# A change to a kernel

A Trainium2 kernel in raw Bass. Each change is traced through the code before it is run; then its result is given, and at the end why.

## The inputs

From the reference program:

~~~python
D_MODEL = 1024
BATCH = 1
SEQ = 512
DEPTH = 1
CHUNK = 64
EPS = 1e-6
FFN_DIM = 2816
GLA_HEADS = 4
GLA_DK = D_MODEL // 2
GLA_DV = D_MODEL
GLA_HK = GLA_DK // GLA_HEADS
GLA_HV = GLA_DV // GLA_HEADS
GLA_GK_RANK = 16
GLA_GATE_NORM = 16.0
SSM_D_INNER = 2 * D_MODEL
SSM_HEADDIM = 64
SSM_HEADS = SSM_D_INNER // SSM_HEADDIM
SSM_GROUPS = 8
SSM_HPG = SSM_HEADS // SSM_GROUPS
SSM_DSTATE = 128
SSM_CONV = 4
SSM_CONV_DIM = SSM_D_INNER + 2 * SSM_GROUPS * SSM_DSTATE
ATT_HEADS = 16
ATT_HD = D_MODEL // ATT_HEADS
ATT_W = ATT_HEADS * ATT_HD
ATT_LEFT_CHUNKS = 8
ATT_MAX_REL = 256
N_BRANCH = 3
IN_SIZES = (GLA_DK, GLA_DK, GLA_DV, GLA_DV, GLA_GK_RANK, SSM_D_INNER, SSM_CONV_DIM, SSM_HEADS, ATT_W, ATT_W, ATT_W, N_BRANCH * D_MODEL)
N_IN = sum(IN_SIZES)
kernel_name = 'hybrid_gla_ssd_chunkattn_macaron'
F32 = jnp.float32
~~~

The reference program's inputs, by name, type and shape:

~~~text
x: float32 [1, 512, 1024]
ffn1_norm: float32 [1, 1024]
ffn1_w_gate: float32 [1, 1024, 2816]
ffn1_w_up: float32 [1, 1024, 2816]
ffn1_w_down: float32 [1, 2816, 1024]
mix_norm: float32 [1, 1024]
w_in: float32 [1, 1024, 15408]
gla_w_gk: float32 [1, 16, 512]
gla_b_gk: float32 [1, 512]
gla_norm: float32 [1, 256]
ssm_conv_w: float32 [1, 4, 4096]
ssm_conv_b: float32 [1, 4096]
ssm_dt_bias: float32 [1, 32]
ssm_A_log: float32 [1, 32]
ssm_D: float32 [1, 32]
ssm_norm: float32 [1, 2048]
attn_rel_bias: float32 [1, 513, 16]
gate_bias: float32 [1, 3072]
w_branch_gla: float32 [1, 1024, 1024]
w_branch_ssm: float32 [1, 2048, 1024]
w_branch_attn: float32 [1, 1024, 1024]
w_out: float32 [1, 1024, 1024]
ffn2_norm: float32 [1, 1024]
ffn2_w_gate: float32 [1, 1024, 2816]
ffn2_w_up: float32 [1, 1024, 2816]
ffn2_w_down: float32 [1, 2816, 1024]
final_norm: float32 [1024]
~~~

## The kernel

This version passes the check below. Parts that the changes do not touch are left out, as marked.

~~~python
from contextlib import ExitStack
import numpy as np
import concourse.bass as bass
from concourse import mybir
F32 = mybir.dt.float32
F32R = mybir.dt.float32r
ALU = mybir.AluOpType
ACT = mybir.ActivationFunctionType
P = 128
T = 512
D = 1024
KT = D // P
FFN = 2816
FT = FFN // P
TT = T // P
CH = 64
NCH = T // CH
HG = 4
NG = 8
HPG = 4
HS = NG * HPG
NQ = 4
EPS = 1e-6
GLA_SCALE = 128 ** -0.5
GATE_NORM = 16.0
ATT_SCALE = 64 ** -0.5
# ... lines 27 to 32 stand in the diff
N_SSM = N_SMALL + 1
N_MERGE1 = N_SSM + 6 * NG
N_GLA = N_MERGE1 + 3 * KT
N_ATT = N_GLA + 6 * HG
N_MERGE2 = N_ATT + 6 * NQ
N_OUT = N_MERGE2 + 4 * KT
N_FFN2 = N_OUT + KT
N_DOWN2 = N_FFN2 + 2 * FT
N_SLABS = N_DOWN2 + 3 * KT
DOWN_K = ((0, 8), (8, 15), (15, 22))
W_SSM = 1
W_MERGE1 = W_SSM + 6 * NG
W_GLA = W_MERGE1 + 2 * KT
W_ATT = W_GLA + 6 * HG
W_MERGE2 = W_ATT + 6 * NQ
MERGE2_HEAD = ((0, 0), (0, 1), (0, 2), (1, 0), (1, 1), (1, 2), (0, 3), (1, 3))
C_N1, C_NM, C_N2, C_NF, C_GN, C_GB, C_GATE, C_CONV, C_GRP = 0, 8, 16, 24, 32, 34, 38, 64, 224
C_ALOG = C_GRP + 6 * NG
# ... lines 51 to 95 left out
def after(name, r, j=0):
    return PER[name] * (r + 1) + j + 1
def last(name, r):
    return PER[name] * (r + 1) + PER[name] if not isinstance(r, int) or r >= 0 else PER[name]
def build(nc, a, out):
    ctx = ExitStack()
    with ctx:
        def sb(name, shape, dt=F32, stack=None):
            return (stack or ctx).enter_context(nc.sbuf_tensor(name, shape, dt))
        h = sb("h", [P, KT, T])
        UH = sb("UH", [P, KT, T], F32R)
        UL = sb("UL", [P, KT, T], F32R)
        RAW = sb("RAW", [P, RING, SLAB])
        WH = sb("WH", [P, RING, SLAB], F32R)
        WL = sb("WL", [P, RING, SLAB], F32R)
        cst = sb("cst", [P, NCST])
        half_gate_bias = sb("half_gate_bias", [P, 3 * KT])
        ident = sb("ident", [P, P])
        ones = sb("ones", [P, P])
        after_s = sb("after_s", [P, P])
# ... lines 116 to 122 stand in the diff
        gconv = sb("gconv", [P, 20])
        ggrp = sb("ggrp", [P, 6])
        gsc = sb("gsc", [P, 24, HPG])
# ... lines 126 to 132 stand in the diff
        acc_pool = sb("acc_pool", [P, T], F32, r)
        sq_pool = sb("sq_pool", [P, T], F32, r)
        sq = sb("sq", [P, 2, T], F32, r)
        diag = sb("diag", [P, TT, P], F32, r)
        HH = sb("HH", [P, FT, T], F32R, r)
        HL = sb("HL", [P, FT, T], F32R, r)
        hid = sb("hid", [P, RING, T], F32, r)
        r.close()
        r = ExitStack()
        SH = sb("SH", [P, 2 * NG, T], F32R, r)
        SL = sb("SL", [P, 2 * NG, T], F32R, r)
        w = ExitStack()
        XT = sb("XT", [P, 2, T], F32, w)
        BT = sb("BT", [P, T], F32, w)
        CT = sb("CT", [P, T], F32, w)
        CV = sb("CV", [P, 2, T], F32, w)
        TH = sb("TH", [P, 2, T], F32, w)
        ZS = sb("ZS", [P, TT, 256], F32, w)
        prep = ExitStack()
        dtv = sb("dtv", [P, T], F32, prep)
# ... lines 153 to 217 left out
        G = ctx.enter_context(nc.psum_tensor("G", [P, 3, T], F32))
        I01 = ctx.enter_context(nc.psum_tensor("I01", [P, 2 * T], F32))
        I2 = ctx.enter_context(nc.psum_tensor("I2", [P, T], F32))
        I34 = ctx.enter_context(nc.psum_tensor("I34", [P, 2 * T], F32))
        sems = {}
        def sem(name):
            sems[name] = ctx.enter_context(nc.semaphore(name))
            return sems[name]
        slab_landed = [sem(f"slab_landed{s}") for s in range(RING)]
        split_hi, split_lo, slab_done = sem("split_hi"), sem("split_lo"), sem("slab_done")
        g_free = [sem(f"g_free{s}") for s in range(3)]
        gate_scaled, gate_ready, gate_rms, hid_ready, hh_ready, hl_ready = (
            sem("gate_scaled"), sem("gate_ready"), sem("gate_rms"), sem("hid_ready"), sem("hh_ready"), sem("hl_ready"))
        h_updated, squared, acc_updated = sem("h_updated"), sem("squared"), sem("acc_updated")
        acc_clear = sem("acc_clear")
        norm_sums, norm_var, norm_rstd, norm_diag, norm_bc = (
            sem("norm_sums"), sem("norm_var"), sem("norm_rstd"), sem("norm_diag"), sem("norm_bc"))
# ... lines 235 to 241 stand in the diff
        dt_act, dt_dve, dt_pe, dt_pool = sem("dt_act"), sem("dt_dve"), sem("dt_pe"), sem("dt_pool")
        gk_act, gk_dve, gk_pe, gk_pool = sem("gk_act"), sem("gk_dve"), sem("gk_pe"), sem("gk_pool")
        bias_landed = [sem(f"bias_landed{s}") for s in range(2)]
        bias_masked = sem("bias_masked")
        taps, pool_squared = sem("taps"), sem("pool_squared")
        for group in ROUND.values():
            for name in group:
                sem(name)
        def inc(ins, name):
            return ins.then_inc(sems[name], 1)
        HID0, GATE0, RES0 = 2, 1, 2
        def update(c):
            bank, k = c % 2, c // 2 % 2
            return (I01, I34)[c // 4][:, bank * T + k * 256:bank * T + (k + 1) * 256]
        def bc(ap, n):
            return ap.unsqueeze(len(ap.shape)).to_broadcast(list(ap.shape) + [n])
        def over_tiles(ap):
            return ap.unsqueeze(1).to_broadcast([P, TT, HS])
        block = ctx.enter_context(nc.Block())
        @block.sync
        def _(sp):
            slabs = a["slabs"]
            def load(n):
                sp.dma_start(RAW[:, n.slot:n.slot + 1, :],
                             slabs[bass.ds(n.value, 1)].rearrange("s p c -> p s c")
                             ).then_inc(slab_landed[n.slot], 16)
            load(At(0))
            sp.dma_start(cst[:], a["cst"]).then_inc(cst_landed, 16)
            for s in range(KT // 2):
# ... lines 271 to 277 stand in the diff
                    sp.wait_ge(split_lo, n.value - (RING - 1))
                    load(n)
            for n in range(N_SLABS // RING * RING, N_SLABS):
                sp.wait_ge(split_lo, n - (RING - 1))
                load(At(n))
        @block.gpsimd
        def _(pool):
            for name, k in ROUND["gpsimd"].items():
                pool.sem_inc(sems[name], k)
            step = [0]
            def link(ins):
                step[0] += 1
                ins.then_inc(consts, 1)
# ... lines 291 to 296 stand in the diff
            link(nc.gpsimd.affine_select(out=after_s[:], in_=ones[:], compare_op=ALU.is_gt, fill=0.0, base=0,
                                         pattern=[[-1, P]], channel_multiplier=1))
            link(nc.gpsimd.memset(after_s[CH:P, 0:CH], 0.0))
            link(nc.gpsimd.affine_select(out=upto_t[:], in_=ones[:], compare_op=ALU.is_ge, fill=0.0, base=0,
                                         pattern=[[1, P]], channel_multiplier=-1))
            link(nc.gpsimd.memset(upto_t[0:CH, CH:P], 0.0))
            link(nc.gpsimd.tensor_copy(causal[0:CH, :], upto_t[0:CH, 0:CH]))
            link(nc.gpsimd.tensor_copy(causal[CH:P, :], upto_t[CH:P, CH:P]))
            assert step[0] == N_CONSTS
            def norm(k):
                pool.wait_ge(norm_var, k + 1)
                nc.gpsimd.tensor_tensor(rstd4[:], var4[:], minus_half[:], ALU.pow).then_inc(norm_rstd, 1)
            def ssm(g):
                pool.wait_ge(sems["xte_ready"], after("xte_ready", g))
                pool.wait_ge(sems["group_norm"], after("group_norm", g))
                d = ggrp[:, 2:6].unsqueeze(1).unsqueeze(3).to_broadcast([P, TT, HPG, CH])
                x4 = XD[:].rearrange("p j (r c) -> p j r c", r=HPG)
                inc(nc.gpsimd.tensor_tensor(x4, x4, d, ALU.mult), "xd_ready")
# ... lines 315 to 319 left out
            def ffn(f):
                def tile(ft, t):
                    pool.wait_ge(gate_ready, FT * f + ft + 1)
                    nc.gpsimd.tensor_tensor(hid[:, t, :], hid[:, t, :], rms[:], ALU.mult).then_inc(gate_rms, 1)
# ... lines 324 to 327 left out
            def dt_softplus():
                step = [0]
                def link(ins):
                    step[0] += 1
                    ins.then_inc(dt_pool, 1)
                    pool.wait_ge(dt_pool, step[0])
# ... lines 334 to 338 left out
                link(g.tensor_tensor(z, e, z, ALU.mult))
                link(g.tensor_tensor(z2, z, z, ALU.mult))
                link(g.tensor_scalar(s, z2, 1.0 / 17, 1.0 / 15, ALU.mult, ALU.add))
                for odd in (13, 11, 9, 7, 5, 3):
                    link(g.tensor_tensor(s, s, z2, ALU.mult))
                    link(g.tensor_scalar(s, s, 1.0 / odd, None, ALU.add))
                link(g.tensor_tensor(s, s, z2, ALU.mult))
                link(g.tensor_scalar(s, s, 2.0, 2.0, ALU.mult, ALU.add))
                link(g.tensor_tensor(s, s, z, ALU.mult))
                link(g.tensor_scalar(low, v, 0.0, None, ALU.max))
                link(g.tensor_tensor(dt, s, low, ALU.add))
                pool.wait_ge(dt_act, 2)
                link(g.tensor_scalar(s, dt, -1.0, None, ALU.mult))
                link(g.tensor_tensor(SC[:, 0:4, :], s.rearrange("p (j h) -> p j h", h=HS), over_tiles(minus_a[:]),
                                     ALU.mult))
                assert step[0] == DA_READY, step
            for m in range(POOL_SQUARES):
                pool.wait_ge(x_landed[m // 2], 16)
                if m:
                    pool.wait_ge(pool_squared, 2 * m - 1)
                dst = sq_pool if m else acc_pool
                nc.gpsimd.tensor_tensor(dst[:], h[:, m, :], h[:, m, :], ALU.mult).then_inc(pool_squared, 1)
                if m:
# ... lines 362 to 367 stand in the diff
                pool.wait_ge(uh_ready, 16 + m + 1)
                nc.gpsimd.tensor_tensor(UL[:, m, :], ut[:, m % 3, :], UH[:, m, :].bitcast(F32),
                                        ALU.subtract).then_inc(ul_ready, 1)
            dt_softplus()
            with pool.Fori(0, NG) as i:
                ssm(i)
            pool.wait_ge(sems["ssm_lo"], last("ssm_lo", NG - 1))
            nc.gpsimd.memset(RM[:], 1.0).then_inc(gk_pool, 1)
            pool.wait_ge(gk_pool, 1)
            nc.gpsimd.memset(RM[:].rearrange("p (c t) -> p c t", t=CH)[:, :, 0:1], 0.0).then_inc(gk_pool, 1)
            for hd in range(HG - 1):
                gla(hd)
            k_last = At(W_GLA + 6 * (HG - 1) + 3)
            pool.wait_ge(g_free[k_last.slot], k_last.read)
            for s in range(2):
                nc.gpsimd.memset(bias[0:CH, s, T - CH:T], MASKED).then_inc(bias_masked, 1)
            gla(HG - 1)
            norm(2)
# ... lines 386 to 388 left out
        def _(pe):
# ... lines 390 to 432 left out
            def tm_tile(n, wn, j, thirds=range(3)):
# ... lines 434 to 436 left out
                dst = G[:, (wn + j // 2).slot, (j % 2) * 256:(j % 2 + 1) * 256]
# ... lines 438 to 445 left out
            def bank_free(wn):
                pe.wait_ge(g_free[wn.slot], wn.free)
            def bank_read(wn):
                pe.wait_ge(g_free[wn.slot], wn.read)
            def norm_total(k):
                pe.wait_ge(acc_updated, RES0 + 8 * k + 8)
                if k == 0:
                    pe.wait_ge(consts, N_CONSTS)
# ... lines 454 to 463 left out
            def ffn(f):
                n0, nd = (N_FFN1, N_DOWN1) if f == 0 else (N_FFN2, N_DOWN2)
                def tile(ft, n):
                    pe.wait_ge(hid_ready, FT * f + ft + 1)
                    fm(G[:, n.slot, :], n, UH, UL)
                    pe.wait_ge(gate_scaled, FT * f + ft + 1)
                    fm(G[:, (n + 1).slot, :], n + 1, UH, UL)
                n = At(n0)
                pe.wait_ge(hid_ready, FT * f + 1)
                fm_fresh(G[:, n.slot, :], n, 3 * f)
                pe.wait_ge(gate_scaled, FT * f + 1)
                for piece in range(6):
                    fm_piece(G[:, (n + 1).slot, :], n + 1, UH, UL, piece)
                    if piece == (3, 1)[f]:
                        norm_total(2 * f)
                norm_spread(2 * f)
                with pe.Fori(0, FT // 3) as i:
                    for t in range(3):
                        tile(3 * i + t + 1, At(n0 + 2 * t + 2, i, 6))
                with pe.Fori(0, KT // 2) as i:
                    for t in range(2):
                        pe.wait_ge(h_updated, 8 * (0, 2)[f] + 2 * i + t + 1)
                        for c, (k0, k1) in enumerate(DOWN_K):
                            n = At(nd + 3 * t + c, i, 6)
                            need_slab(n)
                            pe.wait_ge(hl_ready, FT * f + k1)
                            blocks(I01[:, t * T:(t + 1) * T], n, k0, k1, HH, HL, c == 0,
                                   c == 2).then_inc(slab_done, 1)
            def half(c):
                return slice(CH * (c % 2), CH * (c % 2) + CH)
# ... lines 494 to 501 stand in the diff
                da = SC[:, 0:4, :].rearrange("p j h -> p (j h)")
                mm(I01[:, T:T + 128], upto_t[:], da, start=True, stop=True)
                mm(I01[:, T + 128:T + 256], after_s[:], da, start=True, stop=True)
                for c in range(NCH):
                    dst = I2[:, 32 * (c // 2):32 * (c // 2) + 32] if c % 2 else \
                        I01[:, T + 256 + 16 * c:T + 288 + 16 * c]
                    ins = mm(dst, ones[half(c), :], SC[half(c), c // 2, :], start=True, stop=True)
                ins.then_inc(dt_pe, 1)
            def ssm_turn(g):
                pe.wait_ge(sems["conv_done"], last("conv_done", g))
                pe.wait_ge(sems["ssm_lo"], last("ssm_lo", g - 1))
                pe.wait_ge(sems["cb_masked"], last("cb_masked", g - 1))
                for j in range(TT):
                    for f in range(2):
                        nc.tensor.transpose(I01[:, j * 256 + f * P:j * 256 + (f + 1) * P],
                                            XT[:, f, j * P:(j + 1) * P], ident[:])
                for j in range(TT):
                    ins = nc.tensor.transpose(I2[:, j * P:(j + 1) * P], BT[:, j * P:(j + 1) * P], ident[:])
# ... lines 520 to 543 left out
            def ssm_intra():
                for c in range(NCH):
                    j, s = c // 2, half(c)
                    for rr in range(HPG):
                        ins = mm(I01[s, j * 256 + rr * CH:j * 256 + (rr + 1) * CH], M[s, j, rr, :],
# ... lines 549 to 557 left out
            def turn_back(src, dst, ready, g, done):
                pe.wait_ge(sems[ready], last(ready, g))
                for f in range(2):
                    for j in range(TT):
                        ins = nc.tensor.transpose(dst[:, f * T + j * P:f * T + (j + 1) * P],
                                                  src[:, j, f * P:(f + 1) * P], ident[:])
                inc(ins, done)
            def project(n, wn, kinds, between):
                t = u = 0
                for kind in kinds:
                    if kind == "fm":
                        bank_free(wn + t)
                        fm(G[:, (wn + t).slot, :], n + t, UH, UL)
# ... lines 571 to 579 left out
            def output(n, wn, RH, RL):
                bank_free(wn)
                fm(G[:, wn.slot, :], n, RH, RL)
            def output_half(n, wn, half_no):
# ... lines 584 to 586 left out
                blocks(G[:, wn.slot, :], n, half_no * KT, half_no * KT + KT, SH, SL, half_no == 0,
                       half_no == 1).then_inc(slab_done, 1)
            def output_part(n, wn, k0, k1, RH, RL, begin, end, block0=0):
                for which, (W, R) in enumerate(((WH, RH), (WH, RL), (WL, RH))):
                    for k in range(k0, k1):
                        b = block0 + k - k0
                        ins = mm(G[:, wn.slot, :], W[:, n.slot, b * P:(b + 1) * P], R[:, k, :],
# ... lines 594 to 597 left out
            fm_fresh(G[:, 0, :], At(N_SMALL), 1)
# ... lines 599 to 601 left out
            fm(G[:, wn.slot, :], n, UH, UL)
            norm_spread(1)
            bank_free(wn + 1)
            fm_by_tile(G[:, (wn + 1).slot, :], n + 1)
            dt_turn()
            bank_free(wn + 2)
            fm_fresh(G[:, (wn + 2).slot, :], n + 2, 2)
            bank_free(wn + 3)
            fm(G[:, (wn + 3).slot, :], n + 3, UH, UL)
# ... lines 611 to 616 left out
            pe.wait_ge(dt_act, 6)
            SSM_KINDS = ("fm", "fm", "fm", "fm", "tm")
            with pe.Fori(0, NG - 1) as i:
                project(At(N_SSM + 6, i, 6), At(W_SSM + 6, i, 6), SSM_KINDS, {
                    0: lambda: ssm_turn(i), 1: lambda: ssm_cb_u(i), 3: lambda: (ssm_inter(i), ssm_intra()),
                    7: lambda: turn_back(Y, I01, "ssm_scaled", i, "ssm_turned")})
            g = NG - 1
            n, wn = At(N_MERGE1), At(W_MERGE1)
            output(n, wn, UH, UL)
            ssm_turn(g)
            ssm_cb_u(g)
            output_half(n + 1, wn + 1, 0)
            ssm_inter(g)
            ssm_intra()
            output(n + 2, wn + 2, UH, UL)
            output_half(n + 3, wn + 3, 0)
            turn_back(Y, I01, "ssm_scaled", g, "ssm_turned")
            need_slab(n + 4)
# ... lines 635 to 641 stand in the diff
            ins.then_inc(gk_pe, 1)
            output_part(n + 4, wn + 1, 2 * KT - 2, 2 * KT, SH, SL, False, True, KT - 2)
            output_half(n + 5, wn + 3, 1)
            with pe.Fori(0, 2) as i:
                for t in range(3):
                    n, wn = At(N_MERGE1 + 6 + 3 * t, i, 9), At(W_MERGE1 + 4 + 2 * t, i, 6)
                    output(n, wn, UH, UL)
                    output_half(n + 1, wn + 1, 0)
                    output_half(n + 2, wn + 1, 1)
            def gla_a(hd):
                pe.wait_ge(sems["gla_qh"], after("gla_qh", hd))
                bank_read(At(W_GLA + 6 * hd + 3))
                for c in range(NCH):
                    ins = mm(I2[half(c), (c // 2) * CH:(c // 2 + 1) * CH], KH[:, c * CH:(c + 1) * CH],
                             QH[:, c * CH:(c + 1) * CH], start=True, stop=True)
                inc(ins, "gla_a_done")
                pe.wait_ge(sems["gla_lo"], last("gla_lo", hd - 1))
                for j in range(TT):
                    ins = nc.tensor.transpose(I34[:, j * P:(j + 1) * P], KT_[:, j * P:(j + 1) * P], ident[:])
# ... lines 661 to 674 left out
            def gla_o(hd):
# ... lines 676 to 678 left out
                for c in range(NCH):
                    j, s = c // 2, half(c)
                    dst = I01[s, j * 256:(j + 1) * 256]
# ... lines 682 to 691 left out
            def att_s(q, e):
# ... lines 693 to 699 left out
                for i in (3, 2, 0, 1):
                    dst = {3: I01[:, 0:512], 2: I01[:, 512:896], 0: I01[:, 896:1024], 1: I2[:, 0:256]}[i]
# ... lines 702 to 704 left out
            def att_turn(q, e):
# ... lines 706 to 713 left out
                for i in range(TT):
                    for b in range(i + 1):
                        col = PT_OFF[b] + (i - b) * P
                        dst = I34[:, col:col + P] if b != 2 else I2[:, 256 + (i - b) * P:256 + (i - b + 1) * P]
                        ins = nc.tensor.transpose(dst, PR[:, P_OFF[i] + b * P:P_OFF[i] + (b + 1) * P], ident[:])
                inc(ins, "att_turned")
            def att_pv(q, e):
# ... lines 721 to 725 left out
                for i in range(TT):
                    for b in range(i + 1):
                        col = PT_OFF[b] + (i - b) * P
                        ins = mm(I01[:, i * CH:(i + 1) * CH], PT[:, col:col + P], AV[:, b, e * CH:(e + 1) * CH],
# ... lines 730 to 732 left out
            def att_pieces(q, begin, end):
                for k in range(begin, end):
                    if q == NQ:
                        merge2_piece(k)
                    elif k < 24:
# ... lines 738 to 740 left out
                        fm_piece(G[:, wn.slot, :], n, UH, UL, k % 6)
# ... lines 742 to 758 left out
            def merge2_piece(k):
# ... lines 760 to 762 left out
                fm_piece(G[:, wn.slot, :], n, *BRANCH[kind], k % 6)
# ... lines 764 to 782 left out
            fm_fresh(I01[:, 0:T], At(N_OUT), 0, (MH, ML, mh_ready, ml_ready))
            for m in range(1, KT):
                pe.wait_ge(h_updated, 8 + m + 1)
                fm(I01[:, (m % 2) * T:(m % 2 + 1) * T], At(N_OUT + m), MH, ML)
# ... lines 787 to 790 left out
        def _(act):
# ... lines 792 to 794 left out
            for bank in range(3):
                act.sem_inc(g_free[bank], 1)
            act.preload_act_table_set("silu_and_others")
            A = nc.scalar.activation
            def hi(n):
# ... lines 800 to 804 left out
                nc.scalar.copy(WH[:, n.slot, :], RAW[:, n.slot, :]).then_inc(split_hi, 1)
# ... lines 806 to 824 left out
            def ffn(f):
                n0, nd = (N_FFN1, N_DOWN1) if f == 0 else (N_FFN2, N_DOWN2)
                act.preload_act_table_set("silu_and_others")
                def tile(ft, n, t):
# ... lines 829 to 835 left out
                    nc.scalar.copy(HH[:, bass.ds(ft, 1), :].rearrange("p a t -> p (a t)"),
# ... lines 837 to 859 left out
            def decay_exps():
                act.wait_ge(dt_pe, 2)
                flat = SC[:].rearrange("p r h -> p (r h)")
                A(flat[:, 12 * HS:16 * HS], I01[:, T:T + 128], ACT.Exp).then_inc(dt_act, 1)
                A(flat[:, 8 * HS:12 * HS], I01[:, T + 128:T + 256], ACT.Exp).then_inc(dt_act, 1)
                for odd, src in enumerate((I01[:, T + 256:T + 384], I2[:, 0:128])):
                    A(SC[:, 16 + odd:24:2, :], src.rearrange("p (c h) -> p c h", h=HS), ACT.Exp).then_inc(dt_act, 1)
            def conv_begin(p, t, n, wn):
                raw = isinstance(p, int) and t < 2
                if raw:
                    act.wait_ge(g_free[wn.slot], wn.read)
# ... lines 871 to 874 left out
                inc(A(CV[:, t % 2, :], XT[:, t, :] if raw else G[:, wn.slot, :], ACT.Identity,
# ... lines 876 to 878 left out
            def conv_tanh(p, t, wn):
                if isinstance(p, int) and t < 2:
                    act.wait_ge(raw_taps, t + 1)
                else:
                    act.wait_ge(g_free[wn.slot], wn.read)
                inc(A(TH[:, t % 2, :], CV[:, t % 2, :], ACT.Tanh), "conv_tanh")
            def z_tanh(p, n, wn):
                act.wait_ge(slab_done, n.value + 2)
                act.wait_ge(sems["conv_done"], last("conv_done", p))
                for s in range(2):
                    inc(A(TH[:, s, :], G[:, (wn + s).slot, :], ACT.Tanh, scale=0.5), "z_tanh")
                hi(n + 3)
            def ssm_copy_exp(g):
                act.wait_ge(sems["xb_turned"], after("xb_turned", g))
                act.wait_ge(sems["ssm_y"], last("ssm_y", g - 1))
                inc(nc.scalar.copy(XD[:].rearrange("p j c -> p (j c)"), I01[:]), "x_copied")
                act.wait_ge(sems["u_done"], last("u_done", g - 1))
                inc(nc.scalar.copy(BK[:].rearrange("p j c -> p (j c)"), I2[:]), "b_copied")
# ... lines 897 to 913 left out
            def gate_tanh(wn, slot, n, col):
                act.wait_ge(slab_done, n.value + 1)
                A(gate_th[:, slot, :], G[:, wn.slot, :], ACT.Tanh, bias=half_gate_bias[:, bass.ds(col, 1)],
                  scale=0.5).then_inc(g_free[wn.slot], 1)
            hi(At(0))
            act.wait_ge(cst_landed, 16)
# ... lines 920 to 924 left out
            hi(At(2))
            ffn(0)
            act.preload_act_table_set("exp_and_others")
            hi(At(N_SMALL + 3))
            hi(At(N_SMALL + 4))
            for m in range(KT):
                if m == 2:
                    conv_begin(0, 0, At(N_SSM), At(W_SSM))
                act.wait_ge(ut_ready, m + 1)
                act.wait_ge(*((raw_read, m + 1) if m < KT - 1 else (slab_done, N_SSM + 2)))
                nc.scalar.copy(UH[:, m, :], ut[:, m % 3, :]).then_inc(uh_ready, 1)
            hi(At(N_SMALL + 5))
            act.wait_ge(half_bias, 1)
            def ssm_first():
                n, wn = At(N_SSM), At(W_SSM)
                dt_exp()
                conv_tanh(0, 0, wn)
                conv_begin(0, 1, n + 1, wn + 1)
# ... lines 943 to 948 stand in the diff
                z_tanh(0, n + 4, wn + 4)
                hi(n + 8)
            def ssm_round(p, n, wn, inner):
                for t in range(4):
                    conv_begin(p, t, n + t, wn + t)
                    if t == 0:
                        ssm_copy_exp(inner)
                    conv_tanh(p, t, wn + t)
                ssm_squares(inner)
                z_tanh(p, n + 4, wn + 4)
                evict_hi(I01, SH, 2 * inner, ssm_norm_cols, "ssm_turned", inner, "ssm_hi")
                hi(n + 8)
            ssm_first()
            with act.Fori(0, NG - 1) as i:
                ssm_round(i + 1, At(N_SSM + 6, i, 6), At(W_SSM + 6, i, 6), i)
            g = NG - 1
            n, wn = At(N_MERGE1), At(W_MERGE1)
            gate_tanh(wn, 0, n, KT)
# ... lines 967 to 972 left out
            evict_hi(I01, SH, 2 * g, ssm_norm_cols, "ssm_turned", g, "ssm_hi")
# ... lines 974 to 982 left out
            with act.Fori(0, 2) as i:
                for t in range(3):
                    n, wn = At(N_MERGE1 + 6 + 3 * t, i, 9), At(W_MERGE1 + 4 + 2 * t, i, 6)
                    used = wn + (-3)
                    act.wait_ge(g_free[used.slot], used.read)
# ... lines 988 to 999 left out
            def gla_proj(p, n, wn, inner):
                act.wait_ge(slab_done, n.value + 1)
                act.wait_ge(sems["gla_qt"], last("gla_qt", p - 1))
                nc.scalar.copy(QR[:], G[:, wn.slot, :]).then_inc(g_free[wn.slot], 1)
                hi(n + 3)
                if inner is not None:
                    act.wait_ge(sems["gla_kt_turned"], after("gla_kt_turned", inner))
                    inc(nc.scalar.copy(KK[:].rearrange("p j c -> p (j c)"), I34[:, 0:T]), "gla_kt_copied")
# ... lines 1008 to 1010 left out
                for s in range(2):
                    nc.scalar.copy(GV[:, 2 * s:2 * s + 2, :].rearrange("p j c -> p (j c)"),
                                   G[:, (wn + 1 + s).slot, :]).then_inc(g_free[(wn + 1 + s).slot], 1)
# ... lines 1014 to 1020 left out
                for s in range(2):
                    inc(A(GTH[:, s, :], G[:, (wn + 4 + s).slot, :], ACT.Tanh, scale=0.5), "gla_r_tanh")
# ... lines 1023 to 1026 left out
            def gla_squares(hd):
                act.wait_ge(sems["gla_o_done"], after("gla_o_done", hd))
                squares(lambda j: I01[:, j * 256:(j + 1) * 256], gla_dump, gss4, "gla_squares", hd)
# ... lines 1030 to 1039 left out
            def att_out(q, t, n, wn):
# ... lines 1041 to 1044 left out
                if kind == 0:
                    ins = nc.scalar.mul(dst, G[:, (wn + t).slot, :], ATT_SCALE)
                else:
                    ins = nc.scalar.copy(dst, G[:, (wn + t).slot, :])
                ins.then_inc(g_free[(wn + t).slot], 1)
            def att_v(q, n, wn):
                act.wait_ge(slab_done, n.value + 6)
                act.wait_ge(sems["att_pv"], last("att_pv", q - 1))
                for s in range(2):
                    nc.scalar.copy(AV[:, 2 * s:2 * s + 2, :].rearrange("p j c -> p (j c)"),
                                   G[:, (wn + 4 + s).slot, :]).then_inc(g_free[(wn + 4 + s).slot], 1)
# ... lines 1056 to 1064 left out
            def att_pt(q, e):
                act.wait_ge(sems["att_turned"], after("att_turned", q, e))
                act.wait_ge(sems["att_pv"], after("att_pv", q, e - 1))
                inc(nc.scalar.copy(PT[:, 0:T], I34[:, 0:T]), "att_pt_a")
# ... lines 1069 to 1074 left out
            inc(nc.scalar.copy(KK[:].rearrange("p j c -> p (j c)"), I34[:, 0:T]), "gla_kt_copied")
# ... lines 1076 to 1132 left out
        def _(dve):
# ... lines 1134 to 1142 left out
            def lo(n):
# ... lines 1144 to 1146 left out
                V.tensor_tensor(WL[:, n.slot, :], RAW[:, n.slot, :], WH[:, n.slot, :].bitcast(F32),
                                ALU.subtract).then_inc(split_lo, 1)
# ... lines 1149 to 1155 left out
            def raw_lo(m, stage):
                dve.wait_ge(uh_ready, 8 * stage + m + 1)
                col = (C_N1, C_NM, None, C_N2)[stage]
                V.scalar_tensor_tensor(tile_of(UL, m), tile_of(h, m), cst[:, bass.ds(col + m, 1)],
                                       tile_of(UH, m).bitcast(F32), ALU.mult, ALU.subtract).then_inc(ul_ready, 1)
            def norm_rms(k):
# ... lines 1162 to 1164 left out
                V.tensor_tensor(diag[:], ident[:].unsqueeze(1).to_broadcast([P, TT, P]), bc(rstd4[:], P),
                                ALU.mult).then_inc(norm_diag, 1)
            def take_rms(k):
                dve.wait_ge(norm_bc, k + 1)
                V.tensor_copy(rms[:], I34[:, 0:T]).then_inc(rms_ready, 1)
                dve.wait_ge(rms_ready, k + 1)
            def residual(m, k, n, bank, scale):
                dve.wait_ge(slab_done, n.value + 1)
                V.scalar_tensor_tensor(tile_of(h, m), I01[:, bank * T:(bank + 1) * T], scale, tile_of(h, m),
                                       ALU.mult, ALU.add).then_inc(h_updated, 1)
            def ffn(f):
                n0, nd = (N_FFN1, N_DOWN1) if f == 0 else (N_FFN2, N_DOWN2)
                def tile(ft, n, t):
# ... lines 1178 to 1182 left out
                    V.tensor_tensor(hid[:, t, :], G[:, n.slot, :], rms[:], ALU.mult).then_inc(gate_scaled, 1)
# ... lines 1184 to 1187 left out
                    V.tensor_tensor(hid[:, t, :], G[:, (n + 1).slot, :], hid[:, t, :],
                                    ALU.mult).then_inc(hid_ready, 1)
                    dve.wait_ge(hh_ready, FT * f + ft + 1)
                    V.tensor_tensor(tile_of(HL, ft), hid[:, t, :], tile_of(HH, ft).bitcast(F32),
                                    ALU.subtract).then_inc(hl_ready, 1)
# ... lines 1193 to 1212 left out
            def dt_logits():
                v, size = dtw[:, 0, :], dtw[:, 1, :]
                dve.wait_ge(dt_pe, 1)
                V.tensor_tensor(v.rearrange("p (j h) -> p j h", h=HS),
                                I01[:, 0:128].rearrange("p (j h) -> p j h", h=HS),
# ... lines 1218 to 1224 left out
                V.reciprocal(dtw[:, 5, :], dtw[:, 3, :]).then_inc(dt_dve, 1)
            def dt_to_end():
                dve.wait_ge(dt_act, 6)
                te = SC[:, 8:12, :].rearrange("p j h -> p (j h)")
                V.tensor_tensor(te, te, SC[:, 4:8, :].rearrange("p j h -> p (j h)"), ALU.mult).then_inc(dt_dve, 1)
                V.memset(SS[:, 0, :], 0.0).then_inc(dt_dve, 1)
                dve.wait_ge(dt_dve, 6)
            def raw_evict(t, n, wn):
                dve.wait_ge(slab_done, n.value + 1)
                V.tensor_tensor(XT[:, t, :], G[:, wn.slot, :], rms[:], ALU.mult).then_inc(g_free[wn.slot], 1)
            def norm_mixer():
                def scaled(m):
                    if m >= 3:
                        dve.wait_ge(ul_ready, 16 + m - 2)
                    V.scalar_tensor_tensor(ut[:, m % 3, :], h[:, m, :], cst[:, C_NM + m:C_NM + m + 1], rms[:],
                                           ALU.mult, ALU.mult).then_inc(ut_ready, 1)
                n, wn = At(N_SSM), At(W_SSM)
                norm_rms(1)
# ... lines 1243 to 1250 stand in the diff
                lo(At(N_SMALL + 4))
                for m in range(2, KT):
                    scaled(m)
                    if m < 5:
                        conv_taps(0, 0, n, wn, (m - 1,))
                raw_evict(1, n + 1, wn + 1)
                lo(At(N_SMALL + 5))
            def conv_consts(p):
                dve.wait_ge(sems["conv_begun"], last("conv_begun", p - 1))
                inc(V.tensor_scalar(gconv[:], cst[:, bass.ds(C_CONV + 20 * p, 20)], 0.5, None, ALU.mult), "conv_const")
                dve.wait_ge(sems["conv_const"], after("conv_const", p))
            def group_scalars(g):
                inc(V.tensor_copy(gsc[:], SC[:, :, bass.ds(HPG * g, HPG)]), "group_const")
                dve.wait_ge(sems["group_const"], after("group_const", g))
                dve.wait_ge(sems["intra_done"], last("intra_done", g - 1))
                da = gsc[:, 0:4, :].rearrange("p j r -> p (j r)")
                inc(V.tensor_tensor(M[:].rearrange("p j r t -> p (j r) t"), bc(da, CH),
                                    causal[:].unsqueeze(1).to_broadcast([P, TT * HPG, CH]), ALU.mult), "da_masked")
# ... lines 1269 to 1276 left out
            def conv_taps(p, t, n, wn, taps_back=(1, 2, 3)):
                raw = isinstance(p, int) and t < 2
                cv, src = CV[:, t % 2, :], XT[:, t, :] if raw else G[:, wn.slot, :]
# ... lines 1280 to 1288 left out
                if back == 3:
                    ins.then_inc(raw_taps if raw else g_free[wn.slot], 1)
# ... lines 1291 to 1299 left out
            def z_silu(p, wn):
                for s in range(2):
                    dve.wait_ge(sems["z_tanh"], after("z_tanh", p, s))
                    V.scalar_tensor_tensor(ZS[:, 2 * s:2 * s + 2, :].rearrange("p j c -> p (j c)"), TH[:, s, :], 1.0,
                                           G[:, (wn + s).slot, :], ALU.add,
                                           ALU.mult).then_inc(g_free[(wn + s).slot], 1)
# ... lines 1306 to 1343 left out
            def ssm_y(g):
# ... lines 1345 to 1350 left out
                inc(V.tensor_tensor(yf, yf, I01[:], ALU.add), "ssm_y")
# ... lines 1352 to 1362 left out
            def evict_lo(src, dH, dL, k0, scale, hi_name, g, name):
                for f in range(2):
                    dve.wait_ge(sems[hi_name], after(hi_name, g, f))
                    inc(V.scalar_tensor_tensor(tile_of(dL, k0 + f), src[:, f * T:(f + 1) * T], scale[f],
                                               tile_of(dH, k0 + f).bitcast(F32), ALU.mult, ALU.subtract), name)
            def take_output(wn, gate_wn, n, slot, nt):
                dve.wait_ge(g_free[gate_wn.slot], gate_wn.read)
                dve.wait_ge(slab_done, n.value + 1)
                dst = gate_th[:, slot, :] if nt is None else tile_of(merged, nt)
                V.scalar_tensor_tensor(dst, gate_th[:, slot, :], 1.0, G[:, wn.slot, :],
                                       ALU.add, ALU.mult).then_inc(g_free[wn.slot], 1)
            def merge2_part(nt, kind, n, wn, gate_wn):
                if kind in (1, 3):
                    take_output(wn, gate_wn, n, kind // 2, None)
                    dve.wait_ge(g_free[wn.slot], wn.read)
# ... lines 1378 to 1381 left out
                if kind == 3:
                    dve.wait_ge(mh_ready, nt + 1)
                    V.scalar_tensor_tensor(tile_of(ML, nt), tile_of(merged, nt), 0.5, tile_of(MH, nt).bitcast(F32),
                                           ALU.mult, ALU.subtract).then_inc(ml_ready, 1)
# ... lines 1386 to 1391 left out
            dve.wait_ge(cst_landed, 16)
# ... lines 1393 to 1396 left out
                raw_lo(m, 0)
            lo(At(1))
            for m in range(POOL_SQUARES, KT):
                accumulate(m, 0, m % 2)
            lo(At(2))
            dve.wait_ge(consts, N_CONSTS)
            ffn(0)
            norm_mixer()
            def ssm_first():
                n, wn = At(N_SSM), At(W_SSM)
                dt_logits()
                conv_silu(0, 0)
                conv_taps(0, 1, n + 1, wn + 1)
                dt_reciprocal()
                conv_taps(0, 2, n + 2, wn + 2)
                lo(n + 5)
                conv_silu(0, 1)
                conv_silu(0, 2)
# ... lines 1415 to 1420 stand in the diff
                lo(n + 7)
                lo(n + 8)
            def ssm_round(p, n, wn, inner):
                conv_consts(p)
                group_norm(inner)
                for t in range(4):
                    conv_taps(p, t, n + t, wn + t)
                    lo(n + t + 3)
                    if t == 0:
                        ssm_x(inner)
                    if t == 1:
                        ssm_m(inner)
                        ssm_chain(inner)
                    if t == 3:
                        ssm_y(inner)
                    conv_silu(p, t)
                ssm_scale(inner)
                z_silu(p, wn + 4)
                lo(n + 7)
                evict_lo(I01, SH, SL, 2 * inner, ssm_norm_cols, "ssm_hi", inner, "ssm_lo")
# ... lines 1441 to 1460 left out
            evict_lo(I01, SH, SL, 2 * g, ssm_norm_cols, "ssm_hi", g, "ssm_lo")
# ... lines 1462 to 1467 left out
            for hd in range(HG):
                src = (I01[:, 0:T], I01[:, T:], I34[:, 0:T], I34[:, T:])[hd]
# ... lines 1470 to 1483 left out
            for hd in range(HG):
                dve.wait_ge(gk_act, 2 * hd + 2)
                V.scalar_tensor_tensor(TB[:, hd % 2, :], BB[:, hd, :], 0.0, EX[:, hd, :], ALU.min,
                                       ALU.subtract).then_inc(gk_dve, 1)
# ... lines 1488 to 1495 left out
            def gla_proj(p, n, wn, inner):
                dve.wait_ge(sems["gla_exp"], last("gla_exp", p - 1))
                b3 = chunks(BB[:, p, :])
                inc(V.tensor_tensor(chunks(TB[:, 0, :]), b3, bc(b3[:, :, CH // 2], CH), ALU.subtract), "gla_t")
                inc(V.tensor_tensor(chunks(TB[:, 1, :]), bc(b3[:, :, CH - 1], CH), b3, ALU.subtract), "gla_t")
# ... lines 1501 to 1504 left out
                dve.wait_ge(g_free[wn.slot], wn.read)
# ... lines 1506 to 1515 left out
                inc(V.tensor_tensor(KH[:], G[:, (wn + 3).slot, :], EX[:, 1, :], ALU.mult), "gla_kh")
                V.tensor_tensor(KT_[:], G[:, (wn + 3).slot, :], EX[:, 3, :], ALU.mult).then_inc(g_free[(wn + 3).slot], 1)
                lo(n + 6)
                dve.wait_ge(sems["gla_o_ready"], last("gla_o_ready", p - 1))
                for s in range(2):
                    dve.wait_ge(sems["gla_r_tanh"], after("gla_r_tanh", p, s))
                    V.scalar_tensor_tensor(GR[:, 2 * s:2 * s + 2, :].rearrange("p j c -> p (j c)"), GTH[:, s, :], 1.0,
                                           G[:, (wn + 4 + s).slot, :], ALU.add,
                                           ALU.mult).then_inc(g_free[(wn + 4 + s).slot], 1)
# ... lines 1525 to 1539 left out
            def gla_out(hd):
# ... lines 1541 to 1544 left out
                for j in range(TT):
                    inc(V.scalar_tensor_tensor(GO[:, j, :], I01[:, j * 256:(j + 1) * 256], rstd4[:, j:j + 1],
# ... lines 1547 to 1549 left out
            def att_score(q, e):
# ... lines 1551 to 1556 left out
                for k, i in enumerate((3, 2, 0, 1)):
                    src = {3: I01[:, 0:512], 2: I01[:, 512:896], 0: I01[:, 896:1024], 1: I2[:, 0:256]}[i]
# ... lines 1559 to 1573 left out
            def att_out(q, e):
# ... lines 1575 to 1578 left out
                inc(V.tensor_tensor(AO[:, :, e * CH:(e + 1) * CH],
                                    I01[:, 0:256].rearrange("p (j c) -> p j c", c=CH), bc(rc[:], CH), ALU.mult),
# ... lines 1581 to 1609 left out
                else:
                    merge2_head(4)
            evict_lo(I34, AH, AL, 2 * NQ - 2, (1.0, 1.0), "att_hi", NQ - 1, "att_lo")
            for k in range(5, 8):
                merge2_head(k)
            with dve.Fori(0, 2) as i:
                for k in range(12):
                    wn = At(W_MERGE2 + 8 + k, i, 12)
                    merge2_part(3 * i + k // 4 + 2, k % 4, At(N_MERGE2 + 8 + k, i, 12), wn, wn + (-(k % 2)))
            clear_acc(2)
            for m in range(KT):
                residual(m, 2, At(N_OUT + m), m % 2, 1.0)
                raw_lo(m, 3)
                lo(At(N_OUT + m + 3))
                accumulate(m, 2, m % 2)
            ffn(1)
            norm_rms(3)
            dve.wait_ge(norm_bc, 4)
# ... lines 1628 to 1634 stand in the diff
P_OFF = {3: 0, 2: 512, 0: 896, 1: 1024}
PT_OFF = {0: 0, 1: 512, 3: 896, 2: 1024}
MAX_REL = 256
def fm_slabs(w):
    k = w.shape[0] // P
    return np.ascontiguousarray(w.reshape(k, P, -1, P).transpose(2, 1, 0, 3)).reshape(-1, P, k * P)
def tm_slabs(w):
    t = w.reshape(2, 4, P, -1, 256).transpose(3, 0, 2, 1, 4)
    return np.ascontiguousarray(t).reshape(-1, P, SLAB)
def down_slabs(w):
    t = fm_slabs(w)
    out = np.zeros((t.shape[0], 3, P, SLAB), np.float32)
    for c, (k0, k1) in enumerate(DOWN_K):
        out[:, c, :, 0:(k1 - k0) * P] = t[:, :, k0 * P:k1 * P]
    return out.reshape(-1, P, SLAB)
def interleave(*parts):
    return np.concatenate(parts, axis=1).reshape(-1, P, SLAB)
def lay_out(i):
    sizes = (512, 512, 1024, 1024, 16, 2048, 4096, 32, 1024, 1024, 1024, 3072)
    ends = np.cumsum(sizes)
# ... lines 1655 to 1662 stand in the diff
    xb = fm_slabs(xbc)
    aq_s, ak_s = rounds(fm_slabs(aq), NQ), rounds(fm_slabs(ak), NQ)
    ws = fm_slabs(i["w_branch_ssm"][0]).reshape(KT, P, 2, SLAB).transpose(0, 2, 1, 3)
    merge1 = interleave(gate[1], ws)
    merge1[:6] = merge1[[0, 1, 3, 4, 2, 5]]
    merge2 = interleave(gate[0], rounds(fm_slabs(i["w_branch_gla"][0]), KT), gate[2],
                        rounds(fm_slabs(i["w_branch_attn"][0]), KT))
    merge2[:8] = merge2[[4 * nt + kind for nt, kind in MERGE2_HEAD]]
    stream = [
        interleave(rounds(fm_slabs(i["ffn1_w_gate"][0]), FT), rounds(fm_slabs(i["ffn1_w_up"][0]), FT)),
        down_slabs(i["ffn1_w_down"][0]),
        fm_slabs(small),
        interleave(rounds(xb[0:16], NG), rounds(xb[16:24], NG), rounds(xb[24:32], NG), rounds(tm_slabs(z), NG)),
        merge1,
        interleave(rounds(fm_slabs(q), HG), rounds(tm_slabs(v), HG), rounds(fm_slabs(k), HG), rounds(tm_slabs(r), HG)),
        interleave(aq_s[:, 0:1], ak_s[:, 0:1], aq_s[:, 1:2], ak_s[:, 1:2], rounds(tm_slabs(av), NQ)),
        merge2,
        fm_slabs(i["w_out"][0]),
# ... lines 1681 to 1686 left out
    def cols(at, vec):
        cst[:, at:at + vec.size // P] = vec.reshape(-1, P).T
# ... lines 1689 to 1708 left out
    return {"slabs": slabs, "cst": cst, "rel": rel, "x": x, "wgk": np.ascontiguousarray(i["gla_w_gk"][0])}
# ... lines 1710 to 1721 left out
~~~

## The check

Each version is built for the chip and then run in the instruction-level simulator with its race detector on. The run must end, and the outputs must be finite and agree with the reference within bounds. A version can fail by a data race, a semaphore race, a deadlock, NaN or inf, wrong values, a read of memory that it has not written, or a refusal by the build. The simulator fills memory that was never written with NaN and refuses most reads of bytes that still belong to an earlier tile.

## Change 1, to the kernel above

~~~diff
--- before.py
+++ after.py
@@ -27,6 +27,7 @@
 MASKED = -1.0e30
 SLAB = 1024
 RING = 3
+LR_ROWS = 96
 N_FFN1 = 0
 N_DOWN1 = N_FFN1 + 2 * FT
 N_SMALL = N_DOWN1 + 3 * KT
@@ -116,7 +117,7 @@
         upto_t = sb("upto_t", [P, P])
         causal = sb("causal", [P, CH])
         minus_half = sb("minus_half", [P, TT])
-        LR = sb("LR", [16, T])
+        LR = sb("LR", [LR_ROWS, T], F32R)
         var4 = sb("var4", [P, TT])
         rstd4 = sb("rstd4", [P, TT])
         SC = sb("SC", [P, 24, HS])
@@ -126,7 +127,8 @@
         minus_a = sb("minus_a", [P, HS])
         ut = sb("ut", [P, 3, T])
         gate_th = ut
-        WGK = sb("WGK", [16, 512])
+        wgk_raw = ut[0:LR_ROWS, 2, :]
+        WGK = sb("WGK", [LR_ROWS, 512], F32R)
         rms = sb("rms", [P, T])
         r = ExitStack()
         acc = sb("acc", [P, T], F32, r)
@@ -235,7 +237,8 @@
         ut_ready, uh_ready, ul_ready = sem("ut_ready"), sem("uh_ready"), sem("ul_ready")
         rms_ready, raw_read, raw_taps = sem("rms_ready"), sem("raw_read"), sem("raw_taps")
         x_landed = [sem(f"x_landed{s}") for s in range(KT // 2)]
-        cst_landed, wgk_landed = sem("cst_landed"), sem("wgk_landed")
+        cst_landed, wgk_landed, wgk_split, lr_split = (
+            sem("cst_landed"), sem("wgk_landed"), sem("wgk_split"), sem("lr_split"))
         consts, half_bias, lr_ready = sem("consts"), sem("half_bias"), sem("lr_ready")
         m_sum, m_final, mh_ready, ml_ready = sem("m_sum"), sem("m_final"), sem("mh_ready"), sem("ml_ready")
         out_ready, stored = sem("out_ready"), sem("stored")
@@ -271,7 +274,9 @@
                 sp.dma_start(h[:, 2 * s:2 * s + 2, :], a["x"][:, 2 * s:2 * s + 2, :]).then_inc(x_landed[s], 16)
             load(At(1))
             load(At(2))
-            sp.dma_start(WGK[:], a["wgk"]).then_inc(wgk_landed, 16)
+            sp.wait_ge(consts, N_CONSTS)
+            for k in range(3):
+                sp.dma_start(wgk_raw[32 * k:32 * k + 16, :], a["wgk"]).then_inc(wgk_landed, 16)
             with sp.Fori(1, N_SLABS // RING) as i:
                 for j in range(RING):
                     n = At(j, i, RING)
@@ -291,6 +296,7 @@
                 pool.wait_ge(consts, step[0])
             link(nc.gpsimd.memset(ones[:], 1.0))
             link(nc.gpsimd.memset(minus_half[:], -0.5))
+            link(nc.gpsimd.memset(wgk_raw, 0.0))
             link(nc.gpsimd.memset(ident[:], 0.0))
             link(nc.gpsimd.affine_select(out=ident[:], in_=ident[:], compare_op=ALU.not_equal, fill=1.0, base=0,
                                          pattern=[[-1, P]], channel_multiplier=1))
@@ -362,6 +368,11 @@
                     pool.wait_ge(pool_squared, 2 * m)
                     nc.gpsimd.tensor_tensor(acc_pool[:], acc_pool[:], sq_pool[:], ALU.add).then_inc(pool_squared, 1)
             norm(0)
+            pool.wait_ge(wgk_landed, 3 * 16)
+            nc.gpsimd.tensor_copy(WGK[:], wgk_raw).then_inc(wgk_split, 1)
+            pool.wait_ge(wgk_split, 1)
+            nc.gpsimd.tensor_tensor(WGK[32:64, :], wgk_raw[32:64, :], WGK[32:64, :].bitcast(F32),
+                                    ALU.subtract).then_inc(wgk_split, 1)
             ffn(0)
             norm(1)
             for m in range(KT):
@@ -494,8 +505,8 @@
             def dt_turn():
                 bank_read(At(0))
                 for j in range(TT):
-                    ins = nc.tensor.transpose(I01[:, j * 32:(j + 1) * 32], dtv[32:64, j * P:(j + 1) * P],
-                                              ident[32:64, 32:64])
+                    ins = nc.tensor.transpose(I01[:, j * 32:(j + 1) * 32], dtv[LR_ROWS:P, j * P:(j + 1) * P],
+                                              ident[LR_ROWS:P, LR_ROWS:P])
                 ins.then_inc(dt_pe, 1)
             def dt_sums():
                 pe.wait_ge(dt_pool, DA_READY)
@@ -635,7 +646,7 @@
             output_part(n + 4, wn + 1, KT, 2 * KT - 2, SH, SL, False, False)
             pe.wait_ge(sems["ssm_lo"], last("ssm_lo", NG - 1))
             pe.wait_ge(lr_ready, 1)
-            pe.wait_ge(wgk_landed, 16)
+            pe.wait_ge(wgk_split, 2)
             for hd in range(HG):
                 dst = (I01[:, 0:T], I01[:, T:], I34[:, 0:T], I34[:, T:])[hd]
                 ins = mm(dst, WGK[:, hd * P:(hd + 1) * P], LR[:], start=True, stop=True)
@@ -943,6 +954,7 @@
                 conv_begin(0, 2, n + 2, wn + 2)
                 conv_tanh(0, 1, wn + 1)
                 conv_tanh(0, 2, wn + 2)
+                nc.scalar.copy(LR[:], dtv[0:LR_ROWS, :]).then_inc(lr_split, 1)
                 conv_begin(0, 3, n + 3, wn + 3)
                 conv_tanh(0, 3, wn + 3)
                 decay_exps()
@@ -1243,8 +1255,7 @@
                 lo(At(N_SMALL + 3))
                 conv_consts(0)
                 take_rms(1)
-                V.tensor_tensor(LR[:], G[0:16, 0, :], rms[0:16, :], ALU.mult).then_inc(lr_ready, 1)
-                V.tensor_tensor(dtv[32:64, :], G[32:64, 0, :], rms[32:64, :], ALU.mult).then_inc(g_free[0], 1)
+                V.tensor_tensor(dtv[:], G[:, 0, :], rms[:], ALU.mult).then_inc(g_free[0], 1)
                 scaled(0)
                 scaled(1)
                 raw_evict(0, n, wn)
@@ -1415,6 +1426,9 @@
                 conv_taps(0, 3, n + 3, wn + 3)
                 lo(n + 6)
                 conv_silu(0, 3)
+                dve.wait_ge(lr_split, 1)
+                V.tensor_tensor(LR[64:LR_ROWS, :], dtv[64:LR_ROWS, :], LR[64:LR_ROWS, :].bitcast(F32),
+                                ALU.subtract).then_inc(lr_ready, 1)
                 dt_to_end()
                 group_scalars(0)
                 z_silu(0, wn + 4)
@@ -1628,7 +1642,7 @@
             for m in range(KT):
                 V.scalar_tensor_tensor(h[:, m, :], h[:, m, :], cst[:, C_NF + m:C_NF + m + 1], I34[:, 0:T],
                                        ALU.mult, ALU.mult).then_inc(out_ready, 1)
-N_CONSTS = 10
+N_CONSTS = 11
 DT_ABS, DA_READY = 2, 22
 POOL_SQUARES = 4
 GK_EVICTED = 2 * HG
@@ -1655,8 +1669,9 @@
     win = i["w_in"][0]
     q, k, v, r, lr, z, xbc, dt, aq, ak, av, gates = (win[:, e - s:e] for s, e in zip(sizes, ends))
     small = np.zeros((D, P), np.float32)
-    small[:, 0:16] = lr
-    small[:, 32:64] = dt
+    for at in (0, 32, 64):
+        small[:, at:at + 16] = lr
+    small[:, LR_ROWS:P] = dt
     gate = fm_slabs(gates).reshape(3, KT, 1, P, SLAB)
     def rounds(s, n):
         return s.reshape(n, -1, P, SLAB)
~~~

### Trace

1. The hunks in order.
- `LR_ROWS = 96`: new constant.
- `LR` grows from [16, T] F32 to [96, T] F32R.
- `wgk_raw` aliases `ut[0:96, 2, :]`; `WGK` becomes [96, 512] F32R.
- New semaphores `wgk_split`, `lr_split`.
- SP: waits `consts >= 11`, then three DMAs into `wgk_raw` rows 0:16, 32:48, 64:80, each +16 on `wgk_landed`.
- Pool: one more `link`, a memset of `wgk_raw`.
- Pool: after `norm(0)`, copy into `WGK`, then a subtract on rows 32:64; `wgk_split` reaches 2.
- PE `dt_turn`: reads `dtv[96:128]` and `ident[96:128, 96:128]`.
- PE gk matmul: waits `wgk_split >= 2`; contraction 96.
- ACT `ssm_first`: copy `dtv[0:96]` into `LR`, +1 on `lr_split`.
- DVE `norm_mixer`: two products become one over all of `dtv`; the `lr_ready` increment leaves.
- DVE `ssm_first`: subtract on `LR[64:96]`, +1 on `lr_ready`.
- `N_CONSTS` 10 to 11.
- Host: `lr` at columns 0, 32, 64; `dt` at 96:128.

2. Count of `consts`. Old links: ones, minus_half, ident memset, ident select, after_s twice, upto_t twice, causal twice: 10. With the new memset: 11, so the assert holds. Each link waits for its own increment. SP's wait for 11 follows loads of slabs 0 to 2 and x, and the Pool links need nothing from SP, so no cycle forms.

3. `wgk_raw` writes. The memset is link 3; the DMAs come after `consts >= 11`. They touch disjoint partitions. The only wait is `wgk_landed >= 48`, the full count of all three, so no partial value can meet it. Rows 16:32, 48:64, 80:96 stay 0.

4. Does `ut[:, 2, :]` get overwritten before Pool reads it? The printed writer is `scaled(2)` after `take_rms(1)`, which waits `norm_bc >= 2`. That comes from `norm_spread(1)`, fed by `norm_diag`, fed by `norm_rstd >= 2` from Pool's `norm(1)`. Closer still, Pool's `ffn(0)` follows the subtract and raises `gate_rms`. The subtract's read of `wgk_raw` precedes these in Pool's order, though no Pool wait on `wgk_split >= 2` is printed. Any use of `ut` for the first norm's `UH` lies in left-out lines; `raw_lo` reads `h`, `UH` and a column of `cst` only. The lines do not show a conflict.

5. The split arithmetic. `WGK` rows: 0:16 hi, 32:48 lo (raw minus hi), 64:80 hi. `LR` rows: 0:16 hi, 32:48 hi, 64:80 lo. The sum over 96 partitions is WH·LH + WL·LH + WH·LL, the same three terms as `output_part`. Padding rows of `WGK` are 0, and those of `dtv` are zero columns of `small` times `rms`, so finite. The Pool subtract waits `wgk_split >= 1` before reading `WGK`. PE waits `wgk_split >= 2` and `lr_ready >= 1`; the latter is raised after `dve.wait_ge(lr_split, 1)`, covering the ACT copy too. Values agree.

6. Operand legality on Pool. The copy reads SBUF F32 and writes SBUF F32R. The passing code has Pool writing F32R through `tensor_tensor` into `UL`; a Pool `tensor_copy` into F32R is new. The Trainium skill does not say whether it is refused. The subtract's two inputs both start at partition 32. The DVE subtract's inputs both start at 64, in one quadrant. Ranges 0:96, 32:64 and 64:96 start on multiples of 32.

7. `dt_turn` at partition 96. The inputs are `dtv[96:128, j*128:(j+1)*128]`, shape [32, 128], output `I01[:, 32j:32j+32]` for j = 0..3, columns 0 to 128. The Trainium skill, "TensorE: Matmul & The Clock Gate", states that tile positions follow the operands' start partitions at 0/32/64/96, and reports four row tiles running. It also mentions a quadrant 3 bug in the bus table for column groups; this output starts at partition 0 with 128 columns, so that remark concerns another axis. All four transposes use one row tile, so the rule on different row tiles in one bank is not met among them. `bank_read(At(0))` waits on `g_free[0]`, raised by the single new product. `dt` sits in columns 96:128 of `small`, hence in partitions 96:128. Whether the builder accepts start 96 for a transpose is not shown.

8. The ACT copy `nc.scalar.copy(LR[:], dtv[0:LR_ROWS, :])`: is the DVE write of `dtv` ordered before it? No wait stands directly in front. ACT earlier waits `ut_ready >= m + 1` for m = 0..7. `scaled(0)` follows the `dtv` product on DVE, and the vector queue is strict FIFO. In addition `dt_exp()` precedes the copy; `dt_logits` waits `dt_pe >= 1`, which `dt_turn` raises after `bank_read(At(0))`. The body of `dt_exp` is left out, but `DT_ABS = 2` points to a wait on `dt_dve`. `conv_begin(0, 0)` also waits `g_free[1]` from `raw_evict(0)`, later on DVE. The read is ordered.

9. Lifetime of `dtv`. It belongs to the `prep` stack, and lines 153 to 217, which allocate what reuses its bytes, are left out. Before the change the last read was PE's `dt_turn`. Now ACT reads it after `conv_tanh(0, 2)` and DVE after `conv_silu(0, 3)`. Which writes could reach those bytes first? Round buffers on DVE: `M` is first written in `group_scalars(0)`, after the new subtract and after `dt_to_end`, which ends in `dve.wait_ge(dt_dve, 6)` behind two later DVE instructions. `SS[:, 0, :]` is memset in `dt_to_end`, two instructions after the subtract, same engine, with no wait on `lr_ready`. ACT's `XD` and `BK` writes come in round 0 after `xb_turned`, which waits `conv_done` of group 0; `conv_silu(0, 3)` stands just before the subtract, so that chain does not include it. `ssm_turn` comes after `pe.wait_ge(dt_act, 6)` and a projection whose slab needs `lo(n + 6)`, also before the subtract. However, round 1's `conv_begin(1, 0)` on ACT comes first, and `z_tanh` before it; waits of `conv_begin` are left out, while `gconv` for p = 1 is written by `conv_consts(1)` on DVE after the subtract. That dependence orders ACT's round behind it. Whether `XD` or `SS` overlaps `dtv` at all is not printed.

10. PSUM bank `G[:, 0]`. One DVE read replaces two, one increment of `g_free[0]` as before. `lr_ready` still gets exactly 1. The gk matmuls keep start and stop per bank.

11. Space. `LR` and `WGK` stay at 2 KiB per partition; no growth. Three more semaphores net two; well within 256 as far as printed.

12. Weighing. No printed line gives a certain fault. The remaining risks are a builder refusal of the transpose at partition 96 or of the Pool F32R copy, and an overlap of `dtv` with round buffers. The riskiest new access is the unwaited ACT read of `dtv`, closed by `act.wait_ge(ut_ready, m + 1)` and the `g_free` wait in `conv_begin`. The forecast is a pass.

Verdict before the run: it passes the check (chance of passing: 62 in 100).

### Result

The version failed with a data race.

~~~text
RaceCondition: Serialization hazard (Pool instruction with Q7 core 0 reading SBUF partitions 32-47 then Pool instruction with Q7 core 2 reading SBUF partitions 32-47): the earlier instruction is Pool instruction #26 and engine Pool is only synchronized with Pool instructions through #25 when the current instruction issues; two Q7 cores both reading, or both writing, the same 16 SBUF partitions at the same time can corrupt data and hang the Pool engine (seen on trn2 hardware). Make the Pool engine wait for the earlier instruction's completion before it issues the current one.
Earlier instruction:
I-150 :  PL TensorTensor wait:S[wgk_split]>=1 out=[dt.float32r@WGK_set+16384:[[512, 32], [1, 512]]] in=[dt.float32@ut_set+50176:[[1536, 32], [1, 512]], dt.float32@WGK_set+16384:[[512, 32], [1, 512]]] op=AluOpType.subtract  update:S[wgk_split]++1
Current instruction:
I-152 :  PL TensorTensor wait:S[gate_ready]>=1 out=[dt.float32@hid_set:[[1536, 128], [1, 512]]] in=[dt.float32@hid_set:[[1536, 128], [1, 512]], dt.float32@rms_set:[[512, 128], [1, 512]]] op=AluOpType.mult  update:S[gate_rms]++1
~~~

## Trying a fix

The message names two Pool instructions. The earlier, #26, is the added subtract on `WGK[32:64, :]`; the current one is the `hid` times `rms` product of `ffn(0)`. Q7 cores are counted from an operand's start partition. The subtract starts at 32, so core 0 reads partitions 32-47; the product starts at 0, so core 2 reads them. The product waits `gate_ready >= 1`, and the wait `wgk_split >= 1` covers only the copy, #25. Nothing holds the product until the second increment. The added subtract line, left without a wait behind it, set this off. The repair must make Pool itself wait `wgk_split >= 2`. Directly after the subtract that covers every later Pool instruction once, outside the loops of `ffn`. The other shifted Pool operands, in `after_s`, `upto_t` and `causal`, pass through `link`, which already waits.

~~~diff
--- before.py
+++ after.py
@@ -374,4 +374,5 @@
             nc.gpsimd.tensor_tensor(WGK[32:64, :], wgk_raw[32:64, :], WGK[32:64, :].bitcast(F32),
                                     ALU.subtract).then_inc(wgk_split, 1)
+            pool.wait_ge(wgk_split, 2)
             ffn(0)
             norm(1)
~~~

The copy and the subtract raise `wgk_split` to 2, so the new wait can be met without another engine, and Pool issues the `hid` product only after the subtract has finished. No count, buffer or increment changes. The run stopped early, so later parts are untested: the transpose from partition 96, the longer life of `dtv` against round buffers, and the split sum. The traced order and arithmetic favour a pass. Chance of passing: 84 in 100.

The patched version passed the check.

The run confirms the cause and that no second fault stood behind it in the simulator; the patched version was not run on a chip. The patch cures the fault: Pool cannot issue the first `hid` product before the subtract completes. It keeps the whole change and gives up only the overlap of the subtract with the Pool instruction behind it. No other printed place needs the same wait.

## Why change 1 failed

Two Q7 cores must not read, or write, the same 16 partitions at once, even where two Pool instructions share no tensor. The Trainium skill, "GPSIMD Engine Reference", states that consecutive Pool instructions are no barrier between the cores, which permits the overlap.

In the passing kernel the `ffn` product followed `norm(0)`, whose operands start at partition 0 as the product's do, and the constants that start at partition 64 go through `link`, which waits for completion.

The message reports corruption and hangs on trn2 for this pattern; no chip run is shown.

The trace in hindsight. Step 4 noticed the gap and let it pass: "precedes these in Pool's order, though no Pool wait on `wgk_split >= 2` is printed". It relied on Pool's issue order and asked only whether `ut[:, 2, :]` is overwritten; its answer to that question was not faulted. Issue order does not keep the cores of one instruction apart from the cores of the next. Step 6 checked `32:64` only for alignment and for equal start partitions within one instruction, and did not compare it with the next Pool instruction, while the offset constants such as `causal[CH:P, :]` all wait through `link`.

Step 11 says "Three more semaphores net two"; the change adds two, `wgk_split` and `lr_split`. Step 12 was wrong that "No printed line gives a certain fault": the place for the missing wait, between the subtract and `ffn(0)`, stood in the diff. It named the ACT read of `dtv` as riskiest. That read, the transpose at partition 96, the F32R copy and the `dtv` lifetime all stand unchanged in the patched version, which clears them for the build and the simulator only.

To carry over. When a change adds a Pool instruction, compare the start partitions of its operands with those of the Pool instructions before and after it. Where the starts make two different cores read, or two different cores write, the same 16 partitions, check that Pool waits for the earlier instruction's completion before it issues the later one, even where the two share no tensor.
